# A change to a kernel

A Trainium2 kernel in raw Bass. Each change is traced through the code before it is run; then its result is given, and at the end why.

## The inputs

From the reference program:

~~~python
D_MODEL = 1024
BATCH = 1
SEQ = 256
DEPTH = 1
DEC_BATCH = 8
DEC_SEQ = 1
PAST_LEN = 2048
PAGE_SIZE = 128
MIX_W = D_MODEL
CONV_W = MIX_W // 2
CONV_GROUPS = 4
CONV_K = 3
RET_W = MIX_W // 2
RET_HEADS = 4
RET_HD = RET_W // RET_HEADS
RET_CHUNK = 128
ROPE_BASE = 10000.0
PROJ_W = 3 * CONV_W + 4 * RET_W
N_EXPERTS = 32
TOP_K = 4
D_FF = D_MODEL
SWIGLU_LIMIT = 7.0
SWIGLU_ALPHA = 1.702
EXPERT_BLOCK = 128
RMS_EPS = 1e-6
GN_EPS = 1e-5
kernel_name = "hymba_conv_retention_moe_step"
_drawn_inputs = setup_inputs
def setup_inputs(seed: int = 0) -> dict:
    key = jax.random.key(seed)
    ks = jax.random.split(key, 20)
    f32 = jnp.float32
    nrm = lambda k, s, sc: jax.random.normal(k, s, f32) * sc
    return {
        "x_prompt": nrm(ks[0], (BATCH, SEQ, D_MODEL), 1.0),
        "x_sample": nrm(ks[1], (DEC_BATCH, DEC_SEQ, D_MODEL), 1.0),
        "state_conv": nrm(ks[2], (DEPTH, DEC_BATCH, CONV_K - 1, CONV_W), 1.0),
        "state_ret": nrm(ks[3], (DEPTH, DEC_BATCH, RET_HEADS, RET_HD, RET_HD), 0.5),
        "norm_mix": 1.0 + nrm(ks[4], (DEPTH, D_MODEL), 0.02),
        "w_in": nrm(ks[5], (DEPTH, D_MODEL, PROJ_W), D_MODEL ** -0.5),
        "conv_w": nrm(ks[6], (DEPTH, CONV_K, CONV_W), CONV_K ** -0.5),
        "ret_norm": 1.0 + nrm(ks[7], (DEPTH, RET_W), 0.02),
        "w_out": nrm(ks[8], (DEPTH, MIX_W, D_MODEL), MIX_W ** -0.5),
        "norm_ffn": 1.0 + nrm(ks[9], (DEPTH, D_MODEL), 0.02),
        "w_router": nrm(ks[10], (DEPTH, D_MODEL, N_EXPERTS), D_MODEL ** -0.5),
        "b_router": nrm(ks[11], (DEPTH, N_EXPERTS), 0.01),
        "w_up": nrm(ks[12], (DEPTH, N_EXPERTS, D_MODEL, 2 * D_FF), D_MODEL ** -0.5),
        "b_up": nrm(ks[13], (DEPTH, N_EXPERTS, 2 * D_FF), 0.01),
        "w_down": nrm(ks[14], (DEPTH, N_EXPERTS, D_FF, D_MODEL), D_FF ** -0.5),
        "b_down": nrm(ks[15], (DEPTH, N_EXPERTS, D_MODEL), 0.01),
        "norm_final": 1.0 + nrm(ks[16], (D_MODEL,), 0.02),
    }
def setup_inputs(seed=0):
    import zlib
    import numpy as np
    out = dict(_drawn_inputs(seed))
    spreads = {}
    factors = {'ret_norm': 4.154, 'b_router': 2.799, 'b_up': 8.0, 'b_down': 22.117, 'norm_final': 8.176}
    for name, (base, spread) in spreads.items():
        noise = np.random.default_rng([zlib.crc32(name.encode()), seed]).standard_normal(out[name].shape)
        drawn = base * np.exp(spread * noise) if base else spread * noise
        out[name] = __import__('jax').numpy.asarray(drawn.astype(out[name].dtype))
    for name, factor in factors.items():
        out[name] = (out[name] * factor).astype(out[name].dtype)
    return out
~~~

## The kernel

This version passes the check below. Parts that the changes do not touch are left out, as marked.

~~~python
from contextlib import ExitStack
import concourse.bass as bass
from concourse import mybir
F32 = mybir.dt.float32
BF16 = mybir.dt.bfloat16
I32 = mybir.dt.int32
U32 = mybir.dt.uint32
ALU = mybir.AluOpType
ACT = mybir.ActivationFunctionType
AX = mybir.AxisListType
P = 128
D = 1024
SEQ = 256
NS = 8
T = SEQ + NS
# ... lines 16 to 18 left out
HD = 128
CHUNK = 128
PROJ = 7 * 512
E = 32
TOP = 4
FF = 1024
KT = D // P
CAP = 64
OVER = -(-T // CAP)
# ... lines 28 to 30 left out
GN_EPS = 1e-5
W = 256
UC = 4
DC = 2
# ... lines 35 to 41 stand in the diff
TOK = [(0, 128), (128, 128), (256, NS)]
FIRST_IN = (0, 2, 1)
XC, GB, GC, Q, K, V, G = range(7)
ORDER = [K, Q, V, GC, XC, G, GB]
def hybrid_layer(nc, x_prompt, x_sample, state_conv, state_ret, norm_mix, w_in, conv_w, ret_norm, w_out,
                 norm_ffn, w_router, b_router, w_up, b_up, w_down, b_down, norm_final,
# ... lines 48 to 55 left out
    with ExitStack() as top:
# ... lines 57 to 60 left out
        def sem(name):
            return top.enter_context(nc.semaphore(name))
# ... lines 63 to 65 left out
        ident = sb("ident", [P, P])
# ... lines 67 to 72 left out
        shared = sb("shared", [P, HEADS * (SEQ + 2)])
# ... lines 74 to 81 left out
        tri_b = sb("tri_b", [P, 2, P], BF16)
# ... lines 83 to 86 left out
        bank = top.enter_context(nc.psum_tensor("bank", [P, 8, 512], F32))
# ... lines 88 to 128 left out
        with ExitStack() as ph:
# ... lines 130 to 138 left out
            kr = carve(0, HEADS, T)
            rope = carve(0, 2, T)
# ... lines 141 to 144 left out
            mix_in = carve(1, KT, T)
            tmp = carve(1, HEADS, T)
            xi = carve(1, HEADS, CHUNK)
            w_rt = lay(6176, KT, E)
            xnt = lay(0, KT, T)
            square = lay(5280, 7, P)
            qr = lay(2112, HEADS, T)
            vt = lay(3168, HEADS, T)
            sg = lay(4224, HEADS, T)
# ... lines 154 to 158 left out
            small = lay(6704, 16)
# ... lines 160 to 170 left out
            filled = h_tok[:, 2, 512:640].bitcast(BF16)
            rstd_row = h_tok[:, 0, 0:T]
# ... lines 173 to 177 left out
            diag = h_tok[:, 1, 0:T]
            ones = h_tok[:, 1, 512:512 + P]
            g_pairs = k_tok[0:4, 0, 0:2, :].rearrange("p h e -> p (h e)")
            g_fours = k_tok[0:2, 1, :, :].rearrange("p h e -> p (h e)")
            nc_t = lay(6592, HEADS, 2 + NS)
            nc_rows = shared[0:2 + NS, 0:CONV_W]
            b_rt = lay(6720, E)
            UPPER, MEAN, ONES, DECAY = 0, 1, 2, 3
            HTS, COUNT, BUP = 4, 7, (7, 2)
            PART, LOGIT, RANK = (1, 1, 1), ((0, 0), (1, W), (7, 0)), (4, 4, 5)
            ABOVE, EVERY = 0, 1
            HT0, HT1 = (5, 7), (5, 0, 2)
            C1 = (3, 6)
            stack = lay(6432, E)
# ... lines 192 to 194 left out
            decay = square[:, DECAY:DECAY + HEADS, :]
            x_in = [sem(f"x_in{c}") for c in range(CT)]
# ... lines 197 to 204 stand in the diff
            g_chain = sem("g_chain")
            ssq_done = sem("ssq_done")
            diag_ready = sem("diag_ready")
            rows_t = sem("rows_t")
# ... lines 209 to 215 stand in the diff
            xt_dve = sem("xt_dve")
            proj_psum = sem("proj_psum")
# ... lines 218 to 220 left out
            kv_tok_psum = sem("kv_tok_psum")
            kv_tok = sem("kv_tok")
# ... lines 223 to 231 stand in the diff
            o_ready = sem("o_ready")
# ... lines 233 to 239 stand in the diff
            v_mid_ready = sem("v_mid_ready")
# ... lines 241 to 259 left out
            top_ready = sem("top_ready")
# ... lines 261 to 267 stand in the diff
            xn_zero = sem("xn_zero")
# ... lines 269 to 277 stand in the diff
            logit = rt[:, 0:CT * E].rearrange("p (c e) -> p c e", c=CT)
# ... lines 279 to 306 left out
            spread = lay(2624, 2, SEQ + 32)
            gt = lay(6304, T)[P - E:P]
# ... lines 309 to 315 left out
            half_in = [sem(f"half_in{i}") for i in range(HALVES + 1)]
# ... lines 317 to 375 left out
            H, Y, X, HT, C = 0, 2, 3, 4, 6
# ... lines 377 to 391 left out
            def greatest_load(eng):
                eng.wait_ge(counted, 1)
                return eng.value_load(most[0:1, 0:1], min_val=0, max_val=T)
            def each_overflow(eng, greatest, body, at_round=None, after=None):
                k = eng.alloc_register(f"rounds_{eng.engine.name}")
                eng.reg_mov(k, 0)
                with eng.If(greatest > CAP):
                    with eng.Fori(1, OVER) as r:
                        if at_round is not None:
                            at_round(r)
                        with eng.Fori(0, E) as e:
                            count = eng.value_load(counts[0:1, bass.ds(e, 1)], min_val=0, max_val=T)
# ... lines 404 to 410 left out
            def _(sp):
                sp.dma_start(x_tok[:, 0, :], x_prompt[0, 0:P]).then_inc(x_in[0], 16)
                sp.dma_start(x_tok[:, 1, :], x_prompt[0, P:SEQ]).then_inc(x_in[1], 16)
# ... lines 414 to 421 left out
                sp.dma_start(square[:], c_square[:, 1:8, :]).then_inc(const_in, 16)
# ... lines 423 to 428 left out
                for j in range(2, 2 * len(ORDER) + 4):
# ... lines 430 to 439 left out
                    if j >= 3:
# ... lines 441 to 444 left out
                            store_states(sp)
# ... lines 446 to 458 stand in the diff
                sp.wait_ge(hs_copied, 4)
# ... lines 460 to 473 left out
                for s in range(RING, LAST):
                    if s < RING + HALVES:
# ... lines 476 to 495 left out
                sp.dma_start(g_fin[:], norm_final.rearrange("(a d) -> a d", a=1)
                             .partition_broadcast(P)[:, 0, :]).then_inc(late_in, 16)
# ... lines 498 to 512 left out
            def _(pool):
                pool.memset(minus_half[:], -0.5).then_inc(g_chain, 1)
                chain = [1]
                def root(out, in_, eps, n):
                    chain[0] += 1
                    pool.tensor_scalar(out, in_, eps, None, ALU.add).then_inc(g_chain, 1)
                    pool.wait_ge(g_chain, chain[0])
                    return pool.tensor_tensor(out, out, minus_half[0:n].broadcast_to(list(out.shape)), ALU.pow)
                def scale(summed, at):
                    for i, c in enumerate(FIRST_IN):
                        n = TOK[c][1]
                        pool.wait_ge(summed, i + 1)
                        root(small[0:n, at + 3 + c:at + 4 + c], small[0:n, at + c:at + c + 1], RMS_EPS, n).then_inc(scale_ready, 1)
# ... lines 526 to 528 left out
                def summed_squares(out, a, b):
                    chain[0] += 1
                    pool.tensor_tensor(small[:, out:out + 1], small[:, a:a + 1], small[:, b:b + 1], ALU.add).then_inc(g_chain, 1)
# ... lines 532 to 534 left out
                root(small[:, 9:10], small[:, 9:10], RMS_EPS, P).then_inc(scale_ready, 1)
                pool.wait_ge(ssq2, 3)
                root(small[0:NS, 11:12], small[0:NS, 8:9], RMS_EPS, NS).then_inc(scale_ready, 1)
# ... lines 538 to 540 left out
                pool.tensor_scalar(small[:, 7:8], small[:, 7:8], RMS_EPS, None, ALU.add).then_inc(g_chain, 1)
# ... lines 542 to 544 left out
                pool.tensor_tensor(small[:, 10:11], small[:, 10:11], minus_half[:], ALU.pow).then_inc(scale_ready, 1)
# ... lines 546 to 551 left out
                def last_root(c0, c1, i):
                    pool.wait_ge(fin_ssq, c1)
                    pool.tensor_tensor(st[:, 6 + c0:6 + c1], st[:, c0:c1], st[:, 3 + c0:3 + c1], ALU.add).then_inc(fin_chain, 1)
# ... lines 555 to 561 left out
            def _(pe):
                def turn(out, in_, n):
                    return pe.transpose(out, in_, ident[0:n, 0:n])
# ... lines 565 to 571 stand in the diff
                turn(bank[:, 2, 0:8], rows[0:8, :], 8).then_inc(norm_turned, 1)
                for i, c in enumerate(FIRST_IN):
# ... lines 574 to 582 left out
                def project(j):
                    for m in range(4):
# ... lines 585 to 598 left out
                        for k in range(KT):
# ... lines 600 to 604 left out
                            mm = pe.matmul(bank[:, i % 4, 0:T], w_ring[:, slot, k, m % 2 * P:(m % 2 + 1) * P],
# ... lines 606 to 608 left out
                def run(j):
                    for _ in project(j):
# ... lines 611 to 617 stand in the diff
                    next(first)
                pe.wait_ge(rows_in, 16 * 6)
# ... lines 620 to 647 left out
                for c in range(2):
                    for h in range(HEADS):
# ... lines 650 to 663 stand in the diff
                        pe.wait_ge(s1_ready, 2)
                    for h in range(HEADS):
# ... lines 666 to 670 left out
                    mm.then_inc(o_psum, 1)
                run(5)
                pe.wait_ge(s2_ready, 1)
# ... lines 674 to 680 stand in the diff
                    pe.wait_ge(dev_ready, h + 1)
                    pe.matmul(bank[:, 4 + h, 0:T], square[:, MEAN, :], vt[:, h, :],
# ... lines 683 to 705 left out
                def out_quarter(q, late, ks=range(4)):
                    for a in ks:
                        k = a if late else 4 + a
                        mm = pe.matmul(bank[:, C1[q], 0:W], mix_in[:, k, P:SEQ], wo_slot[2 + late][:, a, q * W:(q + 1) * W],
# ... lines 710 to 712 left out
                def out_samples(i):
                    n, late = i // 2, i % 2
                    for a in range(4):
                        k = a if late else 4 + a
                        for g in range(4):
                            mm = pe.matmul(bank[32 * g:32 * g + NS, 4, n * P:(n + 1) * P], mix_in[:, k, SEQ:T],
# ... lines 719 to 726 left out
                def part_logits(c, ks):
                    n = TOK[c][1]
                    at = P if c == 2 else 0
                    for k in ks:
                        g = k % 4
                        mm = pe.matmul(bank[g * E:(g + 1) * E, PART[c], at:at + n], w_rt[:, k, :], h_t[c][:, k, 0:n],
# ... lines 733 to 735 left out
                def logits(c):
                    n = TOK[c][1]
                    b, at = LOGIT[c]
                    mm = pe.matmul(bank[0:n, b, at:at + E], parts[c], stack, start=True, stop=(c != 1))
                    if c != 1:
                        mm.then_inc(lg_psum, 1)
                def whole_logits(ks):
                    b, at = LOGIT[1]
                    for k in ks:
                        mm = pe.matmul(bank[:, b, at:at + E], h_t[1][:, k, :], w_rt[:, k, :], start=False, stop=(k == KT - 1))
                    if KT - 1 in ks:
                        mm.then_inc(lg_psum, 1)
                def turn_bias(js):
                    for j in js:
                        mm = pe.transpose(bank[:, BUP[j // 4], j % 4 * 2 * E:(j % 4 + 1) * 2 * E],
                                          x_tok[BU[0]:P, 2, j:j + KT * P - KT + 1:KT], ident[BU[0]:P, BU[0]:P])
                    return mm
                def rank(c, which, of, start, stop):
                    return pe.matmul(bank[:, RANK[c], 0:E], tri_b[:, which, :],
# ... lines 755 to 763 left out
                pe.wait_ge(h0_ready, 2)
# ... lines 765 to 771 stand in the diff
                logits(0)
# ... lines 773 to 775 left out
                for k in range(KT):
                    mm = turn(bank[:, HTS, k * NS:(k + 1) * NS], h_tok[0:NS, 2, k * P:(k + 1) * P], NS)
# ... lines 778 to 783 left out
                pe.wait_ge(mask_ready, 1)
# ... lines 785 to 791 stand in the diff
                pe.wait_ge(ht_act, 4)
# ... lines 793 to 805 left out
                rank(2, EVERY, 0, False, True).then_inc(rank_psum, 1)
                def keep_clock(count):
                    for _ in range(count):
                        pe.matmul(bank[:, BUP[0], W:2 * W], xn_p[:, 0, 0, 0:P], xn_p[:, 0, 0, 0:W], start=True, stop=True)
                def gather_first(parts, halves, start, stop):
                    for p in halves:
                        for i, (marks, rows) in enumerate(parts):
                            for half in range(2):
                                at = half * 512 + p * W
                                mm = pe.matmul(bank[half * CAP:(half + 1) * CAP, C1[p], 0:W], marks, rows[:, at:at + W],
# ... lines 816 to 822 stand in the diff
                pe.wait_ge(third, 1)
                gather_first([(pick_b[:, 0, :], xn_p[:, 0, a, :]) for a in range(3)], range(2), True, False)
                rank(1, EVERY, 0, True, False)
                rank(1, EVERY, 2, False, False)
# ... lines 827 to 829 left out
                keep_clock(2)
# ... lines 831 to 833 left out
                keep_clock(1)
# ... lines 835 to 838 left out
                def count_marks():
                    for i, c in enumerate((0, 2, 1)):
                        mm = pe.matmul(bank[:, COUNT, W:W + E], tri_b[:, EVERY, :], mask[:, c, :], start=(i == 0), stop=(i == CT - 1))
                    mm.then_inc(rank_psum, 1)
                def turn_first(p):
                    for j in (2 * p, 2 * p + 1):
                        at = j // 2 * 2 * P + j % 2
                        mm = pe.transpose(bank[:, C1[p], j % 2 * P:(j % 2 + 1) * P], xg[:, at:at + 2 * P - 1:2], ident[:])
                    return mm
# ... lines 848 to 855 stand in the diff
                        pe.wait_ge(spread_copied, n)
# ... lines 857 to 865 left out
                    for i, (marks, rows) in enumerate(parts):
                        for half in range(2):
                            mm = pe.matmul(bank[half * CAP:(half + 1) * CAP, X, :], marks, rows[:, half * 512:(half + 1) * 512],
                                           start=(i == 0), stop=(i == len(parts) - 1))
                    mm.then_inc(xg_psum, 1)
                def turn_x(n):
                    pe.wait_ge(xg_copied, n + 1)
                    for j in range(4):
                        mm = pe.transpose(bank[:, X, j * P:(j + 1) * P], xg[:, j:j + 4 * P - 3:4], ident[:])
                    mm.then_inc(xt_psum, 1)
                def turn_marks(n, gathered):
# ... lines 877 to 880 left out
                    for c, (t0, m) in enumerate(TOK):
                        mm = pe.transpose(bank[:, X, t0:t0 + m], gated_pick[0:m, c, :], ident[0:m, 0:m])
# ... lines 883 to 891 left out
                def turn_h(n):
# ... lines 893 to 895 left out
                    for j in range(KT):
                        mm = pe.transpose(bank[:, HT + j // 4, j % 4 * P:(j % 4 + 1) * P], h_rows[:, j * P:(j + 1) * P],
                                          ident[:])
# ... lines 899 to 908 left out
                def combine(n, c):
# ... lines 910 to 946 left out
                    if fold:
                        for half in range(2):
                            for g in range(4):
                                mm = pe.matmul(bank[0:m, C + half, g * P:(g + 1) * P], ident[:, 32 * g:32 * g + m],
# ... lines 951 to 979 left out
                def await_half(s, half):
                    halved = RING - 1 <= s < RING + HALVES
# ... lines 982 to 986 left out
                def ups(n):
# ... lines 988 to 997 left out
                    for j in range(KT):
# ... lines 999 to 1005 left out
                        elif s < HALVES:
                            mm.then_inc(half_used, 1)
                        if j == 0 and n == 1:
                            turn_h(0)
# ... lines 1010 to 1017 stand in the diff
                            turn_x(n + 1)
# ... lines 1019 to 1022 left out
                        if j == 6 and n == 0:
                            pe.wait_ge(bu_ready, 2)
                            pe.wait_ge(gates_ready, 1)
                            for c, (t0, m) in enumerate(TOK):
                                mm = pe.transpose(bank[0:E, C, t0:t0 + m], gates[0:m, c, :], ident[0:m, 0:m])
# ... lines 1028 to 1031 left out
                def downs(n):
# ... lines 1033 to 1035 left out
                    for i in range(KT // 2):
# ... lines 1037 to 1041 left out
                        elif s < HALVES:
# ... lines 1043 to 1093 left out
            def _(act):
                act.dma_start(ident[:], c_square[:, 0, :]).then_inc(ident_in, 16)
                act.dma_start(rows[0:8, :], norm_mix.rearrange("a (k p) -> (a k) p", p=P)).then_inc(norm_in, 16)
                act.dma_start(x_tok[0:NS, 2, :], x_sample.rearrange("b s d -> (b s) d")).then_inc(x_in[2], 16)
                for i, c in enumerate(FIRST_IN):
# ... lines 1099 to 1102 left out
                    nc.scalar.activation(junk[0:n], x_tok[0:n, c, :].rearrange("p (a b) -> p a b", a=4), ACT.Square,
                                         scale=D ** -0.5, accum_out=small[0:n, c:c + 1]).then_inc(ssq_done, 1)
                act.wait_ge(rstd_spread, 1)
                nc.scalar.activation(rstd_row, bank[:, 4, 0:T], ACT.Copy).then_inc(rstd_spread, 1)
                def out(j, dst, fn=ACT.Copy):
                    for m in range(4):
                        act.wait_ge(proj_psum, 4 * j + m + 1)
                        nc.scalar.activation(dst[:, m, :], bank[:, m, 0:T], fn).then_inc(proj_out, 1)
# ... lines 1111 to 1126 left out
                for b in range(4):
                    act.wait_ge(kv_tok_psum, b + 1)
                    for h in range(HEADS):
                        dst = k_tok[:, b, h, :] if b < 2 else v_tok[:, (b - 2) * HEADS + h, :]
                        ins = nc.scalar.activation(dst, bank[:, 4 + b, h * HD:(h + 1) * HD], ACT.Copy,
                                                   scale=zeta[:, h:h + 1] if b < 2 else 1.0)
                    ins.then_inc(kv_tok, 1)
                out(3, mix_in[:, 0:4])
                act.wait_ge(rotated, 3)
                for c in range(2):
                    act.wait_ge(o_psum, c + 1)
                    nc.scalar.activation(tmp[:, :, c * P:(c + 1) * P],
                                         bank[:, 4 + c, :].rearrange("p (h n) -> p h n", h=HEADS),
                                         ACT.Copy).then_inc(o_ready, 1)
# ... lines 1141 to 1147 stand in the diff
                                         bias=small[:, 14:15]).then_inc(std_ready, 1)
                act.wait_ge(ncv_psum, 1)
                nc.scalar.activation(nc_rows, bank[0:2 + NS, 4, :], ACT.Copy).then_inc(ncv_rows, 1)
                def square_rows(c, a, b, into):
                    rows = TOK[c][1]
                    nc.scalar.activation(sg_flat[0:rows, 1024 - (b - a):1024], h_tok[0:rows, c, a:b], ACT.Square,
                                         scale=D ** -0.5, accum_out=small[0:rows, into:into + 1]).then_inc(ssq2, 1)
# ... lines 1155 to 1158 left out
                def normalize(i, c, dst):
                    n = TOK[c][1]
                    act.wait_ge(scale_ready, CT + i + 1)
                    nc.scalar.activation(dst, h_tok[0:n, c, :], ACT.Copy,
                                         scale=small[0:n, 9 + c:10 + c]).then_inc(xn_ready, 1)
# ... lines 1164 to 1185 left out
                nc.scalar.activation(h_t[2], bank[:, HTS, 0:KT * NS].rearrange("p (k t) -> p k t", k=KT),
# ... lines 1187 to 1214 left out
                act.wait_ge(bu_psum, 1)
# ... lines 1216 to 1219 left out
                for b in range(2):
                    nc.scalar.activation(bias_up[:, :, :, 4 * b:4 * b + 4].rearrange("p e h j -> p j h e"),
                                         bank[:, BUP[b], 0:KT * E].rearrange("p (j h e) -> p j h e", h=2, e=E),
# ... lines 1223 to 1226 left out
                def gather_out(n):
# ... lines 1228 to 1230 left out
                    nc.scalar.activation(xg[:], bank[:, X, :], ACT.Copy).then_inc(xg_copied, 1)
                def spread_out(n):
# ... lines 1233 to 1235 left out
                    nc.scalar.activation(spread[:, n % 2 if isinstance(n, int) else 0, 0:T], bank[:, X, 0:T],
# ... lines 1237 to 1266 left out
                for n in range(E):
# ... lines 1268 to 1273 left out
                    if n == 0:
                        act.wait_ge(gt_psum, 1)
                        nc.scalar.activation(gt[:], bank[0:E, C, 0:T], ACT.Copy).then_inc(gt_ready, 1)
# ... lines 1277 to 1323 left out
            def _(dve):
                chain = [0]
                def link(ins):
                    chain[0] += 1
# ... lines 1328 to 1338 stand in the diff
                    dve.wait_ge(xt_psum1, count)
# ... lines 1340 to 1343 left out
                    weigh_norm(x_raw[:, 4 * half:4 * half + 4, 0:P], XT[0][half], 4 * half, 4 * half + 4, P, 1 + half)
# ... lines 1345 to 1351 stand in the diff
                    dve.wait_ge(scale_ready, i + 1)
                    ts(diag[0:n, t0:t0 + n], ident[0:n, 0:n], small[0:n, 3 + c:4 + c], None, ALU.mult).then_inc(diag_ready, 1)
                dve.wait_ge(rstd_spread, 2)
                dve.wait_ge(xt_dve, 5)
                tt(xnt[:], x_raw[:], rstd_row.rearrange("p (a t) -> p a t", a=1).broadcast_to([P, KT, T]),
                   ALU.mult).then_inc(xt_dve, 1)
                for m in range(4):
                    dve.wait_ge(proj_psum, m + 1)
                    tt(kr[:, m, :], bank[:, m, 0:T], rstd_row, ALU.mult).then_inc(proj_out, 1)
                dve.wait_ge(const_in, 16 * 5)
                dve.wait_ge(vec_ready, 1)
                def rotate(t, scaled):
                    cos = rope[:, 0:1, :].broadcast_to([P, HEADS, T])
                    sin = rope[:, 1:2, :].broadcast_to([P, HEADS, T])
# ... lines 1366 to 1368 left out
                    if scaled:
                        link(tt(t[:, :, :], t[:, :, :], tmp[:, :, :], ALU.add))
                        ts(t[:, :, :], t[:, :, :], HD ** -0.5, None, ALU.mult).then_inc(rotated, 1)
                        dve.wait_ge(rotated, 1)
                    else:
                        tt(t[:, :, :], t[:, :, :], tmp[:, :, :], ALU.add).then_inc(rotated, 1)
# ... lines 1375 to 1383 left out
                dve.wait_ge(proj_out, 12)
# ... lines 1385 to 1399 stand in the diff
                    stt(out=out, in0=total.rearrange("p (g a) -> p g a", a=1).broadcast_to([P, n, HD]), scalar=-1.0 / HD,
                        in1=in_, op0=ALU.mult, op1=ALU.add).then_inc(done, 1)
# ... lines 1402 to 1408 left out
                stt(out=state, in0=state, scalar=route[:, E + CT + HEADS * NS:E + CT + HEADS * NS + 1], in1=outer,
                    op0=ALU.mult, op1=ALU.add).then_inc(snew, 1)
# ... lines 1411 to 1417 stand in the diff
                    if i:
                        dve.wait_ge(summed, i)
                    tt(outer[:, 0:d] if d > 1 else o_part.rearrange("p (a e) -> p a e", a=1), outer[:, 0:d],
                       outer[:, d:2 * d], ALU.add).then_inc(summed, 1)
# ... lines 1422 to 1424 left out
                for m in range(4):
                    dve.wait_ge(proj_out, 16)
                    dve.wait_ge(proj_psum, 16 + m + 1)
                    tt(u_pad[:, m, 2:SEQ + 2], mix_in[:, m, 0:SEQ], bank[:, m, 0:SEQ], ALU.mult).then_inc(v_chain, 1)
                    tt(u_s[:, m, :], mix_in[:, m, SEQ:T], bank[:, m, SEQ:T], ALU.mult).then_inc(xc_used, 1)
# ... lines 1430 to 1436 stand in the diff
                nc.vector.tensor_copy(nc_t[:, :, 0:2], u_pad[:, :, SEQ:SEQ + 2])
                nc.vector.tensor_copy(nc_t[:, :, 2:2 + NS], u_s[:]).then_inc(ncv_ready, 1)
                dve.wait_ge(o_psum, 2)
                dve.wait_ge(s1_ready, 3)
                for h in range(HEADS):
                    ins = stt(out=state1[:, h, :], in0=state1[:, h, :], scalar=float(gammas[h][1]),
                              in1=bank[:, 7, h * P:(h + 1) * P], op0=ALU.mult, op1=ALU.add)
                ins.then_inc(s2_ready, 1)
                cw = lambda j, m: vec[:, 12 + j * 4 + m:13 + j * 4 + m]
                past = vec[:, 24:88].rearrange("p (b j m) -> p j m b", b=NS, j=2)
                def tap(j):
                    for m in range(4):
                        if j == 0:
                            ts(mix_in[:, m, 0:SEQ], u_pad[:, m, 0:SEQ], cw(0, m), None, ALU.mult).then_inc(v_chain, 1)
                            ts(mix_in[:, m, SEQ:T], past[:, 0, m, :], cw(0, m), None, ALU.mult).then_inc(v_chain, 1)
                            continue
                        stt(out=mix_in[:, m, 0:SEQ], in0=u_pad[:, m, j:j + SEQ], scalar=cw(j, m),
                            in1=mix_in[:, m, 0:SEQ], op0=ALU.mult, op1=ALU.add).then_inc(v_chain, 1)
                        src = past[:, 1, m, :] if j == 1 else u_s[:, m, :]
                        stt(out=mix_in[:, m, SEQ:T], in0=src, scalar=cw(j, m), in1=mix_in[:, m, SEQ:T],
                            op0=ALU.mult, op1=ALU.add).then_inc(v_chain, 1)
                    chain[0] += 8
# ... lines 1459 to 1465 stand in the diff
                for h in range(HEADS):
# ... lines 1467 to 1472 left out
                def gate_conv(m):
                    dve.wait_ge(proj_psum, 24 + m + 1)
                    tt(mix_in[:, m, :], mix_in[:, m, :], bank[:, m, 0:T], ALU.mult).then_inc(gated, 1)
# ... lines 1476 to 1486 left out
                def add_rows(c, b, count, at, done):
                    dve.wait_ge(wo_psum, count)
                    tt(h_tok[:, c, at], bank[:, b, 0:at.stop - at.start], x_tok[:, c, at], ALU.add).then_inc(done, 1)
# ... lines 1490 to 1495 left out
                def choose(i, c):
                    n = TOK[c][1]
                    dve.wait_ge(lg_psum, i + 1)
# ... lines 1499 to 1505 stand in the diff
                    link(nc.vector.max_index(idx8[:, c, :], top8[:, c, :], logit[:, c, :]))
                    link(tt(onehot[:, c], iota.rearrange("p (a e) -> p a e", a=1).broadcast_to([P, TOP, E]),
                            idx8[:, c, 0:TOP].rearrange("p (k a) -> p k a", a=1).broadcast_to([P, TOP, E]), ALU.is_equal))
                    ins = nc.vector.tensor_reduce(mask[:, c, :], onehot[:, c].rearrange("p k e -> p e k"), AX.X, ALU.max)
                    if c == 2:
                        link(ins)
                        ins = tt(mask[:, c, :], mask[:, c, :], route[:, E + c:E + c + 1].broadcast_to([P, E]), ALU.mult)
                    ins.then_inc(mask_ready, 1)
                    tt(gate[:, c, :], top[:, c, :], top8[:, c, 0:1].broadcast_to([P, TOP]), ALU.subtract).then_inc(top_ready, 1)
                def place_tokens(i, c):
                    dve.wait_ge(mask_ready, i + 1)
                    dve.wait_ge(rank_psum, i + 1)
                    link(stt(out=rankm[:, c, :], in0=bank[:, RANK[c], 0:E], scalar=1.0,
                             in1=mask[:, c, :], op0=ALU.add, op1=ALU.mult))
                    if c == 2:
                        for a in (32, 64):
                            ins = nc.vector.tensor_copy(rankm[a:a + NS, 2, :], rankm[0:NS, 2, :])
                        link(ins)
# ... lines 1524 to 1536 left out
                tt(h_tok[0:NS, 2, :], h_tok[0:NS, 2, :], x_tok[0:NS, 2, :], ALU.add).then_inc(h2_ready, 1)
# ... lines 1538 to 1556 left out
                def gate_tables():
                    dve.wait_ge(exp_ready, CT)
                    link(nc.vector.tensor_reduce(gsum, gate, AX.X, ALU.add))
# ... lines 1560 to 1563 left out
                    nc.vector.tensor_reduce(gates[:], prod.rearrange("p c k e -> p c e k"), AX.X, ALU.add).then_inc(gates_ready, 1)
                def loads():
                    dve.wait_ge(rank_psum, CT + 1)
                    link(nc.vector.tensor_copy(counts[:], bank[:, COUNT, W:W + E]))
                    nc.vector.tensor_reduce(most[:], counts[:], AX.X, ALU.max).then_inc(counted, 1)
# ... lines 1569 to 1582 left out
                def x_out(n):
# ... lines 1584 to 1586 left out
                    tt(xs[:, n % 2 if isinstance(n, int) else 0].rearrange("p (h j) s -> p j h s", h=2),
                       bank[:, X, :].rearrange("p (j h s) -> p j h s", j=4, h=2),
                       vec[:, 104:112].rearrange("p (h j a) -> p j h a", h=2, a=1).broadcast_to([P, 4, 2, CAP]),
                       ALU.mult).then_inc(xs_ready, 1)
                def bias_clamp(n, e):
# ... lines 1592 to 1596 left out
                    tt(hb[:].rearrange("p h j s -> p j h s"),
                       bank[:, HT:HT + 2, :].rearrange("p a (j h s) -> p (a j) h s", h=2, s=CAP),
                       bias_up[:, e, :, :].rearrange("p a h j -> p j h a").broadcast_to([P, KT, 2, CAP]),
                       ALU.add).then_inc(biased, 1)
# ... lines 1601 to 1603 left out
                def activate(n, used, out=av):
                    dve.wait_ge(clamped, n + 1)
                    dve.wait_ge(lin_ready, n + 1)
                    stt(out=hb[:, 1], in0=hb[:, 1], scalar=1.0, in1=hb[:, 0],
                        op0=ALU.add, op1=ALU.mult).then_inc(lin_used, 1)
# ... lines 1609 to 1613 left out
                def add(q, c, b=C):
# ... lines 1615 to 1620 left out
                    if c == 2 and isinstance(q, int) and q < CT * FOLD:
                        tt(sums, sums, bank[:, b:b + 2, 0:P], ALU.add).then_inc(comb_added, 1)
                        return
                    rows = h_tok[0:m, c, :].rearrange("p (a b) -> p a b", a=2)
                    tt(rows, rows, bank[0:m, b:b + 2, :], ALU.add).then_inc(comb_added, 1)
                def add_bias(c):
# ... lines 1627 to 1630 left out
                    tt(rows, rows, bank[0:m, C:C + 2, :], ALU.add).then_inc(bias_added, 1)
# ... lines 1632 to 1645 left out
                for n in range(E):
# ... lines 1647 to 1657 left out
                    if n >= 2:
                        add(CT * (n - 2), 0)
                    if n < E - 1:
                        x_out(n + 1)
                    if n == 0:
                        loads()
                        nc.vector.memset(sums, 0.0)
                        nc.vector.memset(spread[:, :, T:SEQ + 32], 0.0).then_inc(v_chain, 1)
                        chain[0] += 1
                        dve.wait_ge(v_chain, chain[0])
                    if n >= 2:
                        add(CT * (n - 2) + 1, 1)
                        add(CT * (n - 2) + 2, 2)
# ... lines 1671 to 1676 left out
                for c in range(CT):
                    add(CT * (E - 2) + c, c, CL[c % 2])
                def add_last(p, c):
# ... lines 1680 to 1685 left out
                    tt(rows, rows, bank[0:m, b:b + 2, 0:256], ALU.add).then_inc(comb_added, 1)
# ... lines 1687 to 1691 left out
                for c in range(CT):
                    add_last(1, c)
                    if c == 1:
                        dve.wait_ge(fin_part, CT)
                        ts(st[:, 0:CT], st[:, 0:CT], RMS_EPS, None, ALU.add).then_inc(fin_eps, 1)
                def next_ranks(r):
                    ts(rankm[:], rankm[:], -float(CAP), None, ALU.add).then_inc(ranks_moved, 1)
                    dve.wait_ge(ranks_moved, r)
                    dve.sem_inc(dve_passed, 1)
                def overflow(e, k):
# ... lines 1702 to 1707 left out
                    for c in range(CT):
                        add(CT + CT * n + c, c)
                def weigh_again(k):
                    dve.wait_ge(comb_added, k * CT + SUMS)
                    dve.wait_ge(fin_weighted, CT)
                    for c in range(CT):
                        ins = weigh(c)
                    ins.then_inc(weighed_again, 1)
                    dve.wait_ge(weighed_again, 1)
                    dve.wait_ge(fin_redone, CT)
                    ts(st[:, 0:CT], st[:, 0:CT], RMS_EPS, None, ALU.add).then_inc(weighed_again, 1)
# ... lines 1719 to 1723 left out
def shape_constants():
# ... lines 1725 to 1728 left out
    sq[:, 1] = np.triu(np.ones((P, P)), 1)
# ... lines 1730 to 1741 left out
    at = np.concatenate([np.arange(SEQ), np.full(NS, 2048)]).astype(f)
    ang = (at[None, :] * inv[:, None]).astype(f)
    rope = np.zeros((P, 2, T), f)
# ... lines 1745 to 1749 left out
    for c in range(CT):
        route[:, E + c] = np.arange(P) + c * P < T
# ... lines 1752 to 1756 left out
_INS = ["x_prompt", "x_sample", "state_conv", "state_ret", "norm_mix", "w_in", "conv_w", "ret_norm", "w_out",
        "norm_ffn", "w_router", "b_router", "w_up", "b_up", "w_down", "b_down", "norm_final"]
_OUTS = [(1, SEQ, D), (NS, 1, D), (1, 1, 2, CONV_W), (1, 1, HEADS, HD, HD), (1, NS, 2, CONV_W),
# ... lines 1760 to 1778 left out
~~~

## The check

Each version is built for the chip and then run in the instruction-level simulator with its race detector on. The run must end, and the outputs must be finite and agree with the reference within bounds. A version can fail by a data race, a semaphore race, a deadlock, NaN or inf, wrong values, a read of memory that it has not written, or a refusal by the build. The simulator fills memory that was never written with NaN and refuses most reads of bytes that still belong to an earlier tile.

## Change 1, to the kernel above

~~~diff
--- before.py
+++ after.py
@@ -35,7 +35,7 @@
 CPR = UC + DC
 FIRST = CPR + 1
 RING = 10
-HALVES = 2
+HALVES = 10
 PAIRED = (4, 28)
 SPLIT = 16
 LAST = E * CPR
@@ -197,8 +197,7 @@
             const_in = sem("const_in")
             ident_in = sem("ident_in")
             rows_in = sem("rows_in")
-            misc_in = sem("misc_in")
-            b_rt_in = sem("b_rt_in")
+            router_in = sem("router_in")
             state_in = sem("state_in")
             win = [sem(f"win{s}") for s in range(2)]
             v_chain = sem("v_chain")
@@ -209,7 +208,6 @@
             vec_ready = sem("vec_ready")
             norm_in = sem("norm_in")
             norm_turned = sem("norm_turned")
-            fill_ready = sem("fill_ready")
             xt_psum1 = sem("xt_psum1")
             win_half = sem("win_half")
             rstd_spread = sem("rstd_spread")
@@ -223,9 +221,8 @@
             s_tok_psum = sem("s_tok_psum")
             s_tok = sem("s_tok")
             s_packed = sem("s_packed")
-            sc_psum = sem("sc_psum")
+            sc_kv_psum = sem("sc_kv_psum")
             sc_ready = sem("sc_ready")
-            kv_psum = sem("kv_psum")
             s1_ready = sem("s1_ready")
             s2_ready = sem("s2_ready")
             o_psum = sem("o_psum")
@@ -233,7 +230,6 @@
             snew = sem("snew")
             parts_in = sem("parts_in")
             summed = sem("summed")
-            os_psum = sem("os_psum")
             gn_psum = sem("gn_psum")
             first_half = sem("first_half")
             dev_ready = sem("dev_ready")
@@ -261,7 +257,6 @@
             exp_ready = sem("exp_ready")
             mask_ready = sem("mask_ready")
             rank_psum = sem("rank_psum")
-            tri_ready = sem("tri_ready")
             bu_in = sem("bu_in")
             bu_psum = sem("bu_psum")
             bu_ready = sem("bu_ready")
@@ -269,9 +264,9 @@
             xn_ready = sem("xn_ready")
             xc_used = sem("xc_used")
             gated = sem("gated")
-            w_rt_ready = sem("w_rt_ready")
+            router_ready = sem("router_ready")
             scale_ready = sem("scale_ready")
-            eps_ready = sem("eps_ready")
+            fills_ready = sem("fills_ready")
             state1_out = sem("state1_out")
             state_out = sem("state_out")
             rt = qr[:, :, :].rearrange("p h n -> p (h n)")[:, CT * TOP * E:]
@@ -446,13 +441,13 @@
                         if j % 2 and k < FIRST - 1:
                             sp.dma_start(ring_a[:, k, :], chunk_src(stream[k])).then_inc(landed[k], 16)
                         if j == 3:
-                            sp.dma_start(w_rt[:], w_router[0].rearrange("(k p) e -> p k e", p=P)).then_inc(misc_in, 16)
+                            sp.dma_start(w_rt[:], w_router[0].rearrange("(k p) e -> p k e", p=P)).then_inc(router_in, 16)
                         if j == 17:
                             sp.wait_ge(state_out, 16)
                             sp.dma_start(ring_a[:, FIRST - 1, :], chunk_src(stream[FIRST - 1])).then_inc(landed[FIRST - 1], 16)
                             sp.wait_ge(o_psum, 2)
                             sp.dma_start(b_down_sb, b_down[0]).then_inc(late_in, 16)
-                sp.dma_start(b_rt[:], b_router.partition_broadcast(P)[:, 0, :]).then_inc(b_rt_in, 16)
+                sp.dma_start(b_rt[:], b_router.partition_broadcast(P)[:, 0, :]).then_inc(router_in, 16)
                 for half, p0 in enumerate(BU):
                     sp.dma_start(x_tok[p0:p0 + E, 2, :], b_up[0, :, half * FF:(half + 1) * FF]).then_inc(bu_in, 16)
                 sp.dma_start(conv_sample[0, :, 0, :], state_conv[0, :, 1, :]).then_inc(out_done, 16)
@@ -565,7 +560,7 @@
                 def keep_warm(count):
                     for _ in range(count):
                         pe.matmul(bank[:, 1, 0:2 * P], filled[:, 0:P], filled, start=True, stop=True)
-                pe.wait_ge(fill_ready, 1)
+                pe.wait_ge(fills_ready, 1)
                 keep_warm(17)
                 pe.wait_ge(ident_in, 16)
                 pe.wait_ge(norm_in, 16)
@@ -611,7 +606,7 @@
                         pass
                 first = project(0)
                 next(first)
-                pe.wait_ge(eps_ready, 4)
+                pe.wait_ge(fills_ready, 5)
                 pe.wait_ge(diag_ready, CT)
                 pe.matmul(bank[:, 4, 0:T], ones, diag, start=True, stop=True).then_inc(rstd_spread, 1)
                 for _ in range(3):
@@ -650,14 +645,14 @@
                         at = slice(c * CHUNK, (c + 1) * CHUNK)
                         mm = pe.matmul(bank[:, 6 + c, h * P:(h + 1) * P], kr[:, h, at], qr[:, h, at],
                                        start=True, stop=True)
-                    mm.then_inc(sc_psum, 1)
+                    mm.then_inc(sc_kv_psum, 1)
                 run(4)
                 pe.wait_ge(sc_ready, 2)
                 for c in range(2):
                     for h in range(HEADS):
                         mm = pe.matmul(bank[:, 6 + c, h * P:(h + 1) * P], k_tok[:, c, h, :], v_tok[:, c * HEADS + h, :],
                                        start=True, stop=True)
-                    mm.then_inc(kv_psum, 1)
+                    mm.then_inc(sc_kv_psum, 1)
                 pe.wait_ge(v_mid_ready, 2)
                 for c in range(2):
                     if c == 1:
@@ -674,7 +669,7 @@
                 pe.wait_ge(o_ready, 2)
                 pe.wait_ge(o_mid_ready, 2)
                 pe.matmul(bank[:, 4, 0:HEADS * NS], o_part, route[:, E + CT:E + CT + HEADS * NS],
-                          start=True, stop=True).then_inc(os_psum, 1)
+                          start=True, stop=True).then_inc(o_psum, 1)
                 last = project(6)
                 next(last)
                 for h in range(HEADS):
@@ -765,7 +760,7 @@
                 turn_rows(0, range(4, KT), HT0[1])
                 out_rows(1, 1, (0, 1))
                 pe.wait_ge(ht_act, 2)
-                pe.wait_ge(w_rt_ready, 2)
+                pe.wait_ge(router_ready, 3)
                 part_logits(0, range(KT))
                 out_rows(1, 1, (2,))
                 pe.wait_ge(part_lg, 2)
@@ -785,7 +780,6 @@
                 logits(2)
                 pe.wait_ge(h1_ready, 1)
                 turn_rows(1, range(0, 4), HT1[0])
-                pe.wait_ge(tri_ready, 1)
                 rank(0, ABOVE, 0, True, True).then_inc(rank_psum, 1)
                 out_quarter(1, 0, (1, 2, 3))
                 out_quarter(0, 1)
@@ -816,7 +810,8 @@
                                                start=(start and i == 0), stop=(stop and i == len(parts) - 1))
                     return mm
                 pe.wait_ge(first_piece, 1)
-                keep_clock(5)
+                pe.wait_ge(bu_in, 32)
+                turn_bias(range(0, 4))
                 pe.wait_ge(ht_dve, 1)
                 whole_logits((6, 7))
                 pe.wait_ge(pick_in, 1)
@@ -848,8 +843,7 @@
                 keep_clock(2)
                 pe.wait_ge(first_half, 2)
                 turn_first(0).then_inc(first_half, 1)
-                pe.wait_ge(bu_in, 32)
-                turn_bias(range(0, 4))
+                turn_bias(range(4, 8)).then_inc(bu_psum, 1)
                 def gather(n):
                     pe.wait_ge(pick_ready, n)
                     if not isinstance(n, int):
@@ -1010,8 +1004,8 @@
                         if j == 0 and n == 0:
                             pe.wait_ge(xg_copied, 1)
                             turn_first(1).then_inc(xt_psum, 1)
+                        if j == 2 and n == 0:
                             count_marks()
-                            turn_bias(range(4, 8)).then_inc(bu_psum, 1)
                         if j == (1 if n else 4) and n < E - 1:
                             gather(n + 1)
                         if j == (3 if n else 6) and n < E - 1:
@@ -1141,7 +1135,7 @@
                 for m in range(4):
                     act.wait_ge(proj_psum, 4 * 5 + m + 1)
                     nc.scalar.activation(sg[:, m, :], bank[:, m, 0:T], ACT.Silu).then_inc(proj_out, 1)
-                act.wait_ge(eps_ready, 2)
+                act.wait_ge(fills_ready, 3)
                 for h in range(HEADS):
                     act.wait_ge(gn_psum, h + 1)
                     nc.scalar.activation(vt[:, h, :], bank[:, 4 + h, 0:T], ACT.Sqrt,
@@ -1328,11 +1322,11 @@
                     ins.then_inc(v_chain, 1)
                     dve.wait_ge(v_chain, chain[0])
                 tt, ts, stt = nc.vector.tensor_tensor, nc.vector.tensor_scalar, nc.vector.scalar_tensor_tensor
-                nc.vector.memset(filled, 1.0).then_inc(fill_ready, 1)
-                nc.vector.memset(small[:, 6:14], 0.0).then_inc(eps_ready, 1)
-                nc.vector.memset(small[:, 14:15], GN_EPS).then_inc(eps_ready, 1)
-                nc.vector.memset(diag[:, SEQ:T], 0.0).then_inc(eps_ready, 1)
-                nc.vector.memset(ones, 1.0).then_inc(eps_ready, 1)
+                nc.vector.memset(filled, 1.0).then_inc(fills_ready, 1)
+                nc.vector.memset(small[:, 6:14], 0.0).then_inc(fills_ready, 1)
+                nc.vector.memset(small[:, 14:15], GN_EPS).then_inc(fills_ready, 1)
+                nc.vector.memset(diag[:, SEQ:T], 0.0).then_inc(fills_ready, 1)
+                nc.vector.memset(ones, 1.0).then_inc(fills_ready, 1)
                 dve.wait_ge(norm_turned, 1)
                 nc.vector.tensor_copy(vec[:, 0:8], bank[:, 2, 0:8]).then_inc(norm_turned, 1)
                 def weigh_norm(out, in_, k0, k1, n, count):
@@ -1345,7 +1339,7 @@
                 weigh_norm(x_raw[:, :, SEQ:T], bank[:, 3, 0:KT * NS].rearrange("p (k t) -> p k t", k=KT), 0, KT, NS, 4)
                 for half in range(2):
                     weigh_norm(x_raw[:, 4 * half:4 * half + 4, P:SEQ], XT[1][half], 4 * half, 4 * half + 4, P, 5 + half)
-                dve.wait_ge(eps_ready, 4)
+                dve.wait_ge(fills_ready, 5)
                 dve.wait_ge(ident_in, 16)
                 for i, c in enumerate(FIRST_IN):
                     t0, n = TOK[c]
@@ -1385,15 +1379,15 @@
                 for a, src in enumerate((kr, qr, vt)):
                     nc.vector.tensor_copy(packed[:, a, :].rearrange("p (b h) -> p h b", h=HEADS),
                                           src[:, :, SEQ:T]).then_inc(s_packed, 1)
-                dve.wait_ge(misc_in, 16)
+                dve.wait_ge(router_in, 16)
                 for k in range(KT):
                     ins = ts(w_rt[:, k, :], w_rt[:, k, :], vec[:, 88 + k:89 + k], None, ALU.mult)
-                ins.then_inc(w_rt_ready, 1)
+                ins.then_inc(router_ready, 1)
                 dve.wait_ge(ident_in, 16)
                 dve.wait_ge(const_in, 16 * 5)
                 nc.vector.tensor_copy(tri_b[:, ABOVE, :], square[:, UPPER, :])
-                nc.vector.tensor_copy(tri_b[:, EVERY, :], square[:, ONES, :]).then_inc(tri_ready, 1)
-                nc.vector.tensor_reduce(stack, ident[:].rearrange("p (g e) -> p e g", e=E), AX.X, ALU.add).then_inc(w_rt_ready, 1)
+                nc.vector.tensor_copy(tri_b[:, EVERY, :], square[:, ONES, :]).then_inc(router_ready, 1)
+                nc.vector.tensor_reduce(stack, ident[:].rearrange("p (g e) -> p e g", e=E), AX.X, ALU.add).then_inc(router_ready, 1)
                 def less_mean(out, in_, total, n, done):
                     nc.vector.tensor_reduce(total, in_, AX.X, ALU.add).then_inc(done, 1)
                     dve.wait_ge(done, 1)
@@ -1411,7 +1405,7 @@
                 dve.wait_ge(snew, 1)
                 link(tt(outer, state, q_part.rearrange("p (d a) -> p d a", a=1).broadcast_to(every), ALU.mult))
                 for c in range(2):
-                    dve.wait_ge(sc_psum, c + 1)
+                    dve.wait_ge(sc_kv_psum, c + 1)
                     tt(scores[:, c], bank[:, 6 + c, :].rearrange("p (h n) -> p h n", h=HEADS), decay,
                        ALU.mult).then_inc(sc_ready, 1)
                 for i, d in enumerate((16, 8, 4, 2, 1)):
@@ -1430,7 +1424,7 @@
                 chain[0] += 4
                 dve.wait_ge(v_chain, chain[0])
                 dve.wait_ge(xc_used, 4)
-                dve.wait_ge(kv_psum, 1)
+                dve.wait_ge(sc_kv_psum, 3)
                 dve.wait_ge(parts_in, 48)
                 less_mean(state1_mid, bank[:, 6, :].rearrange("p (h n) -> p h n", h=HEADS), state_mids, HEADS, s1_ready)
                 nc.vector.tensor_copy(state1, bank[:, 6, :].rearrange("p (h n) -> p h n", h=HEADS)).then_inc(s1_ready, 1)
@@ -1459,7 +1453,7 @@
                     dve.wait_ge(v_chain, chain[0])
                 for j in range(3):
                     tap(j)
-                dve.wait_ge(os_psum, 1)
+                dve.wait_ge(o_psum, 3)
                 nc.vector.tensor_copy(tmp[:, :, SEQ:T], bank[:, 4, 0:HEADS * NS].rearrange("p (b h) -> p h b", h=HEADS)
                                       ).then_inc(o_ready, 1)
                 dve.wait_ge(o_ready, 3)
@@ -1499,7 +1493,7 @@
                     dve.wait_ge(scale_ready, CT + i + 1)
                     b, col = LOGIT[c]
                     if i == 0:
-                        dve.wait_ge(b_rt_in, 16)
+                        dve.wait_ge(router_in, 32)
                     link(stt(out=logit[0:n, c, :], in0=bank[0:n, b, col:col + E],
                              scalar=small[0:n, 9 + c:10 + c], in1=b_rt[0:n, :], op0=ALU.mult, op1=ALU.add))
                     link(nc.vector.max(top8[:, c, :], logit[:, c, :]))
~~~

### Trace

1. The hunks in order.
- `HALVES` goes from 2 to 10. This touches `half_in`, `half_used`, the ring loads and `await_half`.
- `misc_in` and `b_rt_in` become `router_in`.
- `fill_ready` and `eps_ready` become `fills_ready`.
- `sc_psum` and `kv_psum` become `sc_kv_psum`.
- `os_psum` folds into `o_psum`.
- `tri_ready` and `w_rt_ready` become `router_ready`, and the wait before `rank(0, ABOVE, ...)` is removed.
- `keep_clock(5)` is replaced by the `bu_in` wait and `turn_bias(range(0, 4))` (bank 7, columns 0:256).
- `turn_bias(range(4, 8))` (bank 2) with `bu_psum` moves ahead of `ups(0)`.
- `count_marks()` (bank 7, columns 256:288) moves from j == 0 to j == 2.

2. `HALVES`. `half_in` has HALVES+1 = 11 entries. The test `RING - 1 <= s < RING + HALVES` selects s = 9..19, which is 11 chunks, so the count agrees. The loader tests `s < RING + HALVES` from s = 10, and the consumers free halves for `s < HALVES`, s = 0..9, so there is one freed half per early reload. Chunks 0 to 3 are ups of round 0, 4 to 7 are ups of round 1, and 8 and 9 are downs of round 0. Both `ups` and `downs` carry an `elif s < HALVES` branch, so downs chunks 8 and 9 are covered as well. Chunk 9 is halved on arrival and freed by half. The first trip s = 10 reuses slot 0, the middle trip s = 15 reuses slot 5, and the last halved trip s = 19 reuses slot 9. The wait values themselves are left out.

3. Semaphore count. `half_in` adds 8. The merges remove one each for `router_in`, `fills_ready`, `sc_kv_psum`, `o_psum` and `router_ready`, 5 in all, for a net of +3. The Trainium skill's overview page gives 256 semaphores per core. The full total cannot be formed from the printed lines.

4. `router_in`. Can the `b_rt` DMA help meet `dve.wait_ge(router_in, 16)` before `w_rt` has landed? The DMA page warns that two transfers in flight on one semaphore can fill each other's count. SP issues `b_rt` only after the j loop, whose last trip (`range(2, 18)`, j = 17) does `sp.wait_ge(o_psum, 2)`. PE gives `o_psum` after `pe.wait_ge(sc_ready, 2)`, and DVE raises `sc_ready` after its `router_in` wait in program order. So the first 16 is consumed before the second DMA starts, and the later wait of 32 covers both.

5. `fills_ready`. All five increments are DVE memsets in queue order: `filled` = 1, zeros = 2, `GN_EPS` = 3, `diag` = 4, `ones` = 5. The waits are PE 1 for `filled`, ACT 3 for `GN_EPS`, and PE and DVE 5 for the rest. Each old `eps_ready` value is shifted by one, which is right.

6. `sc_kv_psum` and `o_psum`. PE increments `sc_kv_psum` at scores c = 0, 1 and then at kv c = 0, 1, giving 1 to 4 on one engine that completes matmuls in order. DVE waits 1 and 2 for scores and 3 for bank 6 of kv. Bank 7 is read after `o_psum` 2, which follows kv on PE. `o_psum` reaches 1 and 2 in the c loop and 3 at the `o_part` matmul, and the DVE wait of 3 before copying bank 4 matches.

7. `router_ready`. DVE raises it at `w_rt`, then `tri_b` EVERY, then `stack`. PE waits 3 before `part_logits(0, ...)`, earlier on its queue than `rank(0, ABOVE, ...)`. The removed wait is covered, including the unsignalled ABOVE copy, which precedes EVERY on DVE's queue.

8. The early `turn_bias(0..4)`. Does it overwrite `LOGIT[2]`, which is bank 7 columns 0:32, before DVE reads it? The replaced `keep_clock(5)` also wrote bank 7 at this spot. The `rank(2, ...)` matmuls before it lead to `rank_psum` for a mask that `choose` makes after reading those logits; some of the mask waits are left out. Its input is held by `pe.wait_ge(bu_in, 32)`, and SP issued those DMAs after waits already met. Later `keep_clock` calls write columns 256:512 with start set. By the PSUM page that clears bits and not data, so the transposed bias stays.

9. `turn_bias(4..8)` writes bank 2 columns 0:256. The earlier tenant is `HT1[2]` = 2, whose reader is covered by `pe.wait_ge(ht_dve, 1)` and the `whole_logits((6, 7))` ahead of it, as far as the printed lines go. The next tenant is Y = 2 in `downs(0)`, after `pe.wait_ge(bu_ready, 2)` at j == 6. Nothing printed puts another write there in between.

10. `count_marks`. Before, it preceded `bu_psum` on PE, so ACT's read of bank 7 came after it. Now `bu_psum` comes first, and ACT may read `bank[:, BUP[0], 0:KT * E]` (bank 7, columns 0:256) while PE writes bank 7 columns 256:288. The bytes differ, but the PSUM page makes a same bank and quadrant access by two engines a collision. The printed waits between are `xg_copied` 1 at j == 0 and the up-chunk loads; `bu_ready` 2 is only at j == 6. ACT's copies are two short activations of 256 columns that can start at `bu_psum`. PE must then wait for the first x piece, run j = 0, wait for `xg_copied`, transpose, and run j = 1 and j = 2. That spacing makes actual overlap unlikely, but it is timing, not an order. The waits inside `ups` before j == 2 and ACT's lines ahead of the copies are left out.

11. `loads` on DVE waits `rank_psum` CT + 1, still raised by `count_marks` on PE ahead of the rest of `ups(0)`. DVE reaches `loads` inside round n = 0, so the two-trip move makes no cycle. `bu_psum` is raised earlier than before, so ACT's wait cannot become stuck on it.

12. The merged semaphores keep exact values on single producers or ordered DMAs, and the halving is generic in `HALVES`. The riskiest new access is the bank 7 write of `count_marks` against ACT's bias copy. It is separated by about two trips of matmuls and possibly by unprinted waits. No overlap in bytes exists, and none in time is shown. The forecast leans to a pass, with a bank conflict as the main alternative.

Verdict before the run: it passes the check (chance of passing: 60 in 100).

### Result

The version failed with a data race.

~~~text
PsumBankConflict: PSUM bank conflict (core 0): Activation READ(bank) and the earlier PE WRITE(bank) both use PSUM bank 7, partitions 0-31, and nothing orders them: the earlier instruction is PE instruction #549 and engine Activation is only synchronized with PE instructions through #538.
Prior Instruction I-1225 :  PE Matmult out=[dt.float32@bank_set+3840:[[4096, 128], [1, 32]]] in=[dt.bfloat16@mask_set+32:[[96, 128], [1, 32]], dt.bfloat16@tri_b_set+128:[[256, 128], [1, 128]]] start_tensor_calc=False stop_tensor_calc=True tile_size=(128, 128) tile_position=(0, 0)  update:S[rank_psum]++1
Current Instruction I-5091 : ACT Activation out=[dt.float32@bias_up_set:[[512, 128], [1, 4], [8, 2], [16, 32]]] in=[dt.float32@bank_set+3584:[[4096, 128], [1, 256]], 0, 1, 0] func=ActivationFunctionType.Copy  update:S[bu_ready]++1
~~~

## Trying a fix

Step 10 of the trace found this. PE #549, at +3840, is the last `count_marks()` matmul in bank 7. The ACT read at +3584 is the first bias copy, ordered only through #538. PE must wait for that copy's `bu_ready` increment.

~~~diff
--- before.py
+++ after.py
@@ -1006,4 +1006,5 @@
                             turn_first(1).then_inc(xt_psum, 1)
                         if j == 2 and n == 0:
+                            pe.wait_ge(bu_ready, 1)
                             count_marks()
                         if j == (1 if n else 4) and n < E - 1:
~~~

The first `bu_ready` increment sits on the bank 7 copy, so its read ends before `count_marks()` writes. The message shows that copy depends on PE only through #538, before `count_marks()`, so the wait should close no cycle. The second increment follows on ACT's queue and is harmless. The main risk is a second fault hidden behind this one, likely in left-out lines that use `HALVES` as 10 or in the merged semaphores. Chance of passing: 77 in 100.

The patched version passed the check.

The run confirms that the added wait removes the bank conflict and closes no cycle; the patched version was not run on a chip. The patch cures the fault and keeps the new place of `count_marks()`. The wait is not the only way to order the two: raising `bu_psum` after `count_marks()`, as the kernel before the change did, also orders them. PE gives up running those matmuls, and what follows them on its queue, beside the first bias copy. That no other instruction raises `bu_ready` earlier rests on left-out lines. No run tested any other hunk alone.

## Why change 1 failed

The deciding rule is on the Trainium skill's PSUM page: two engines on one bank and quadrant at the same time collide, even at disjoint columns. In the kernel before the change, `count_marks()` stood directly ahead of the `turn_bias` that raised `bu_psum`. PE matmuls complete in program order, so ACT's wait on that increment covered both. That page measures error 1004 and wrong reads where such accesses overlap. A run on the chip could end with that error or with wrong values whenever timing brings them together (not run).

The trace in hindsight. Step 10 found the exact pair, banks and columns. It then said "That spacing makes actual overlap unlikely, but it is timing, not an order" and left it there. Step 12 turned this into a pass with "none in time is shown".

The check runs with a race detector, and the lack of an order is itself the fault. The moved `bu_psum` increment pointed to this before the run, since it now precedes `count_marks` on PE and the printed ACT wait reaches no further.

Step 10 also leaned on ACT's copy running first, at `bu_psum`. The message calls the PE write the earlier instruction and the ACT read the current one, so the assumed two-trip gap does not describe the recorded order. The patched version turns that assumption into an order.

Step 2 assigns chunks 0 to 9 to rounds and phases, but the order of `stream` is not printed. The semaphore arithmetic of step 3 holds: +8 and −5 give +3. No run showed a second fault.

To carry over. When an increment moves ahead of another write by the same engine to the same PSUM bank and quadrant, check whether the reader's wait still covers that write, even at disjoint columns. Distance in time is not an order.
